# A change to a kernel

A Trainium2 kernel in Tile. Each change is traced through the code before it is run; then its result is given, and at the end why.

## The inputs

From the reference program:

~~~python
D_MODEL = 1024
BATCH = 1
SEQ = 256
DEPTH = 2
N_HEADS = 16
HEAD_DIM = D_MODEL // N_HEADS
ROPE_DIM = HEAD_DIM // 4
ROPE_THETA = 500000.0
ATTN_SCALE = HEAD_DIM ** -0.5
DILATED_PAIRS = ((128, 1), (512, 4), (2048, 16))
N_DIL = len(DILATED_PAIRS)
BAND_BLOCK = 128
MOBA_BLOCK = 256
MOBA_TOPK = 3
MOBA_QCHUNK = 128
D_FF = 2816
CONV_WIDTH = 3
RMS_EPS = 1e-6
N_LAYERS_A = (DEPTH + 1) // 2
N_LAYERS_B = DEPTH // 2
DEPTH_2 = 1
ATT_HEADS = 8
HEAD_DIM_2 = 64
D_ATT = ATT_HEADS * HEAD_DIM_2
Q_BLOCK = 128
ATT_SCALE = HEAD_DIM_2 ** -0.5
FORGET_BIAS_MEAN = 2.0
D_CONV = 256
CONV_WIDTH_2 = 31
POOL_WINDOWS = (2, 4, 8, 16)
N_POOL = len(POOL_WINDOWS)
POOL_GROUP = 64
D_POOL = N_POOL * POOL_GROUP
D_MIX = D_ATT + D_CONV + D_POOL
D_IN = 3 * D_ATT + ATT_HEADS + 2 * D_CONV + D_POOL
FFN_CONV_WIDTH = 3
EPS = 1e-6
NEG = -1e30
_drawn_inputs = setup_inputs
def setup_inputs(seed=0):
    out = dict(first_inputs(seed))
    for name, value in second_inputs(seed + 1).items():
        if name != "x":
            out[name + "_2"] = value
    return out
def setup_inputs(seed=0):
    import zlib
    import numpy as np
    out = dict(_drawn_inputs(seed))
    spreads = {}
    factors = {'b_q_norm': 3.173,
     'b_k_norm': 3.525,
     'ffn_conv_b': 4.743,
     'norm1_g_2': 5.416,
     'q_norm_g_2': 8.0,
     'k_norm_g_2': 8.0,
     'conv_dw_b_2': 6.513,
     'conv_ln_g_2': 33.474,
     'conv_ln_b_2': 34.803,
     'norm2_g_2': 5.31}
    for name, (base, spread) in spreads.items():
        noise = np.random.default_rng([zlib.crc32(name.encode()), seed]).standard_normal(out[name].shape)
        drawn = base * np.exp(spread * noise) if base else spread * noise
        out[name] = __import__('jax').numpy.asarray(drawn.astype(out[name].dtype))
    for name, factor in factors.items():
        out[name] = (out[name] * factor).astype(out[name].dtype)
    return out
~~~

## The kernel

This version passes the check below. Parts that the changes do not touch are left out, as marked.

~~~python
from contextlib import ExitStack
import concourse.bass as bass
import concourse.tile as tile
from concourse import mybir
from concourse._compat import with_exitstack
F32 = mybir.dt.float32
F32R = mybir.dt.float32r
AF = mybir.ActivationFunctionType
ALU = mybir.AluOpType
AX = mybir.AxisListType
PSUM = bass.MemoryType.PSUM
P = 128
S = 256
D = 1024
KT = 8
HD = 64
DFF = 2816
NPAIR = DFF // P
CH = 2048
PAD = 30
BIG = 1.0e30
EPS = 1e-6
def layout():
    o, n = {}, 0
    for name, w in (
        ("g_attn0", 8), ("qkA", 6), ("qkB", 2), ("qkC", 2), ("ropeg", 128), ("early", 0),
        ("g_ffn0", 8), ("g_attn1", 8), ("g_ffn1", 8), ("g_n1", 8), ("g_n2", 8),
        ("ffn0", NPAIR * 8), ("ffn1", NPAIR * 8), ("ffn2", NPAIR * 6),
        ("dw", 62), ("dwb", 2), ("lng", 2), ("lnb", 2), ("psc", 2), ("bf", 1),
    ):
        o[name] = n
        n += w
    o["n"] = n
    c, m = {}, 0
    for name, w in (
        ("ident", 128), ("csA", 48), ("csB", 48), ("early", 0), ("maskA", 1024), ("maskB", 384),
        ("inv", 512), ("tri", 128),
    ):
        c[name] = m
        m += w
    c["n"] = m
    return o, c
# ... lines 43 to 66 left out
):
    nc = tc.nc
    V, A, G, T = nc.vector, nc.scalar, nc.gpsimd, nc.tensor
    VO, CO = layout()
    ctx.enter_context(tc.manual_schedule(engines={mybir.EngineType.PE}))
    one = ctx.enter_context(tc.tile_pool(name="one", bufs=1))
    wp = ctx.enter_context(tc.tile_pool(name="wp", bufs=4))
    qkvp = ctx.enter_context(tc.tile_pool(name="qkvp", bufs=2))
    tp = ctx.enter_context(tc.tile_pool(name="tp", bufs=2))
    sm = ctx.enter_context(tc.tile_pool(name="sm", bufs=4))
    pmm = ctx.enter_context(tc.tile_pool(name="pmm", bufs=4, space=PSUM))
    pb = ctx.enter_context(tc.tile_pool(name="pb", bufs=4, space=PSUM))
    def mm_bank(name):
        return pmm.tile([P, 2, 256], F32, tag="mm", name=name)
    def b_bank(name):
        return pb.tile([P, 512], F32, tag="b", name=name)
    def t2k(name):
        return tp.tile([P, 512], F32, tag="t2k", name=name, bufs=8)
    cst = one.tile([P, CO["n"]], F32, name="cst", tag="cst")
    vec = one.tile([P, VO["n"]], F32, name="vec", tag="vec")
    x = one.tile([P, KT, S], F32, name="x", tag="x")
    xh = one.tile([P, KT, S], F32R, name="xh", tag="xh")
    xl = one.tile([P, KT, S], F32R, name="xl", tag="xl")
    HC = CH // 2
    def halves(c):
        return [c[:, :HC], c[:, HC:]]
    def paired(cs):
        (a, b), (c, d) = halves(cs[0]), halves(cs[1])
        return [[a, c, b, d]] + [halves(c) for c in cs[2:]]
    def flat(ls):
        return [u for l in ls for u in l]
    LAG = 3
    def ffn_units(up, down):
        ups = paired([up[i] for i in range(NPAIR)])
        dns = flat([halves(down[i]) for i in range(NPAIR // 2)])
        r, n = list(ups[0]), 0
        for i in range(2, NPAIR):
            r += ups[i - 1]
            if i >= LAG:
                r.append(dns[i - LAG])
        return r + dns[NPAIR - LAG :]
# ... lines 108 to 117 left out
    NU = len(units)
    raws, parts = {}, {}
    state = {"load": 0, "split": 0, "next": 0}
    def pieces(i):
        return [(q * HC // 2, (q + 1) * HC // 2) for q in range(2)] if i < 2 else [(0, HC)]
    def load_to(n):
        while state["load"] < min(n, NU):
            i = state["load"]
            r = wp.tile([P, HC], F32, tag="raw", name=f"raw{i}", bufs=4)
            src = units[i]
            for q, (c0, c1) in enumerate(pieces(i)):
                nc.sync.dma_start(r[:, c0:c1], src[:, c0:c1])
                if i < 2:
                    k = 4 * i + 2 * q
                    nc.sync.dma_start(x[:, k : k + 2], xp[:, k : k + 2])
            raws[i] = r
            state["load"] += 1
    def split_to(n):
        while state["split"] < min(n, NU):
            i = state["split"]
            load_to(i + 1)
            r = raws.pop(i)
            hi = wp.tile([P, HC], F32R, tag="hi", name=f"hi{i}", bufs=7)
            lo = wp.tile([P, HC], F32R, tag="lo", name=f"lo{i}", bufs=7)
            for c0, c1 in pieces(i):
                A.activation(hi[:, c0:c1], r[:, c0:c1], AF.Copy)
                V.tensor_sub(lo[:, c0:c1], r[:, c0:c1], hi[:, c0:c1])
            parts[i] = (hi, lo)
            state["split"] += 1
    AHEAD = 3
    def next_half():
        i = state["next"]
        state["next"] += 1
        split_to(i + 1 + AHEAD)
        load_to(i + 1 + AHEAD + 3)
        return parts.pop(i)
    VE, CE = VO["early"], CO["early"]
# ... lines 155 to 157 left out
    load_to(4)
    def vcol(name, i=0):
        return vec[:, VO[name] + i : VO[name] + i + 1]
    def cpart(name, w, off=0):
        return cst[:, CO[name] + off : CO[name] + off + w]
    ident = cpart("ident", P)
    ones = one.tile([P, P], F32, name="ones", tag="ones")
    G.memset(ones, 1.0)
    epst = one.tile([P, 1], F32, name="epst", tag="epst")
    G.memset(epst, EPS)
    us = []
    for i in range(3):
        u = one.tile([P, 2, PAD + S], F32, name=f"u{i}", tag=f"u{i}")
        G.memset(u[:, :, 0:PAD], 0.0)
        us.append(u)
    gq = one.tile([P, 10], F32, name="gq", tag="gq")
    V.tensor_scalar(gq, vec[:, VO["qkA"] : VO["qkA"] + 10], -0.125, None, op0=ALU.mult)
    def rope_tables(csname, gi, name):
        cs = cpart(csname, 48).rearrange("p (a t f) -> p a t f", a=3, t=2)
        g = vec[:, VO["ropeg"] + gi * 16 : VO["ropeg"] + gi * 16 + 16]
        cg = one.tile([P, 2, 16], F32, name=f"cg{name}", tag=f"cg{name}")
        sg = one.tile([P, 2, 16], F32, name=f"sg{name}", tag=f"sg{name}")
        for h in range(2):
            gb = g[:, None, h * 8 : h * 8 + 8].to_broadcast([P, 2, 8])
            G.tensor_tensor(cg[:, :, h * 8 : h * 8 + 8], cs[:, 0], gb, op=ALU.mult)
            o = 1 - h
            G.tensor_tensor(sg[:, :, o * 8 : o * 8 + 8], cs[:, 1 + h], gb, op=ALU.mult)
        return cg, sg
    tables = [None]
    def ln_exp_set(after):
        with tc.issue_after(after.ins):
            tables[0] = A.preload_act_table_set("natural_log_exp_and_others")
    def act_le(*a, **k):
        with tc.issue_after(tables[0].ins):
            return A.activation(*a, **k)
    def split_x(k0, gname):
        for k in (k0, k0 + 1):
            A.activation(xh[:, k], x[:, k], AF.Copy, scale=vcol(gname, k))
            V.scalar_tensor_tensor(
                xl[:, k], x[:, k], vcol(gname, k), xh[:, k], op0=ALU.mult, op1=ALU.subtract
            )
    def square_x(k0, gname, sst):
        src = x[:, k0 : k0 + 2].rearrange("p a b -> p (a b)")
        if k0 == 0:
            A.activation(sst, src, AF.Square)
        else:
            sq = t2k(f"sq_{gname}_{k0}")
            A.activation(sq, src, AF.Square)
            G.tensor_tensor(sst, sst, sq, op=ALU.add)
    def evac_x(accs, gname, sst):
        for m in range(4):
            xs = x[:, 2 * m : 2 * m + 2]
            V.tensor_tensor(xs, accs[m], xs, op=ALU.add)
            split_x(2 * m, gname)
            square_x(2 * m, gname, sst)
    def new_sst(name):
        return sm.tile([P, 512], F32, tag="sst", name=name, bufs=1)
    def rstd_feature(sst, name):
        ps = b_bank(f"rs_{name}")
        for h in range(2):
            T.matmul(ps[:, :S], ones, sst[:, h * S : (h + 1) * S], start=h == 0, stop=h == 1)
        r = one.tile([P, S], F32, tag="rstd", name=f"rstd_{name}")
        act_le(r, ps[:, :S], AF.Ln, scale=1.0 / D, bias=epst)
        act_le(r, r, AF.Exp, scale=-0.5)
        return r
    def rstd_token(sst, name):
        ps = b_bank(f"rt_{name}")
        for t in range(2):
            for h in range(2):
                T.matmul(
                    ps[:, t : t + 1],
                    sst[:, h * S + t * P : h * S + (t + 1) * P],
                    ones[:, 0:1],
                    start=h == 0,
                    stop=h == 1,
                )
        ev = sm.tile([P, 2], F32, tag="ev", name=f"ev_{name}")
        r = sm.tile([P, 2], F32, tag="rt", name=f"rtt_{name}")
        act_le(r, ps[:, 0:2], AF.Ln, scale=1.0 / D, bias=epst)
        V.tensor_scalar(ev, ps[:, 0:2], EPS / D, EPS * EPS, op0=ALU.mult, op1=ALU.add)
        act_le(r, r, AF.Exp, scale=-0.5)
        return ev, r
    class Chunk:
        def __init__(self, name, token):
            self.token, self.n, self.k, self.part = token, 0, 0, None
            self.ps = mm_bank(name) if token else b_bank(name).rearrange("p (j s) -> p j s", j=2)
        def run(self, k1):
            while self.k < k1:
                k = self.k
                self.k += 1
                if k % 4 == 0:
                    self.part = [
                        y.rearrange("p (k c) -> p k c", k=4)
                        if self.token
                        else y.rearrange("p (k j c) -> p k j c", k=4, j=2)
                        for y in next_half()
                    ]
                h, l = (y[:, k % 4] for y in self.part)
                for j in range(2):
                    if self.token:
                        a, b = xh[:, k, j * P : (j + 1) * P], xl[:, k, j * P : (j + 1) * P]
                        ops = ((a, h), (a, l), (b, h))
                    else:
                        ops = ((h[:, j], xh[:, k]), (h[:, j], xl[:, k]), (l[:, j], xh[:, k]))
                    for w, r in ops:
                        T.matmul(self.ps[:, j], w, r, start=self.n == 0, stop=self.n == 6 * KT - 1)
                        self.n += 1
    class Chunks:
        def __init__(self, name, token, n, stats=None, pair=True):
            self.name, self.token, self.n, self.i = name, token, n, 0
            self.open, self.stats, self.pair = [], stats, pair
        def chunk(self, i):
            c = Chunk(f"{self.name}{i}", self.token)
            c.run(4)
            sched.tick()
            c.run(KT)
            return c
        def next(self):
            i = self.i
            self.i += 1
            if i == 0:
                if self.pair:
                    self.open = [Chunk(f"{self.name}{j}", self.token) for j in range(2)]
                    for k in (4, 6, KT):
                        for c in self.open:
                            c.run(k)
                elif self.stats:
                    self.open = [self.chunk(j) for j in range(2)]
                if self.stats:
                    self.res = self.stats()
            if i < len(self.open):
                return self.open[i].ps
            return self.chunk(i).ps
    class Sched:
        def __init__(self):
            self.now, self.q = 0, []
        def at(self, d, f):
            self.q.append((self.now + d, f))
        def tick(self):
            self.now += 1
            due = [e for e in self.q if e[0] <= self.now]
            self.q = [e for e in self.q if e[0] > self.now]
            for _, f in sorted(due, key=lambda e: e[0]):
                f()
        def drain(self):
            while self.q:
                self.tick()
    sched = Sched()
    def hl_tiles(name):
        hh = tp.tile([P, S], F32R, tag="hh", name=f"hh_{name}", bufs=9)
        hl = tp.tile([P, S], F32R, tag="hl", name=f"hl_{name}", bufs=9)
        return hh, hl
    class Back:
        def __init__(self, name, n):
            self.name, self.n, self.done, self.accs = name, n, 0, None
        def feed(self, *tiles):
            if self.accs is None:
                self.accs = [mm_bank(f"{self.name}_acc{m}") for m in range(4)]
            i = self.done
            parts = [next_half() for _ in tiles]
            for m in range(8):
                c = slice(m * P, (m + 1) * P)
                for d, ((hh, hl), (hi, lo)) in enumerate(zip(tiles, parts)):
                    for q, (l, r) in enumerate(((hi[:, c], hh), (hi[:, c], hl), (lo[:, c], hh))):
                        T.matmul(
                            self.accs[m // 2][:, m % 2], l, r,
                            start=i == 0 and d == 0 and m % 2 == 0 and q == 0,
                            stop=i + d == self.n - 1 and m % 2 == 1 and q == 2,
                        )
            self.done += len(tiles)
    def ffn(name, rstd, vname, bias):
        back = Back(name, NPAIR)
        ups = Chunks(f"{name}_up", False, NPAIR, rstd)
        ready = []
        ncol = 4 if bias else 3
        for i in range(NPAIR):
            ps = ups.next()
            rs = ups.res
            u = us[i % 3]
            V.tensor_tensor(u[:, :, PAD:], ps, rs[:, None, :].to_broadcast([P, 2, S]), op=ALU.mult)
            c = t2k(f"{name}_c{i}").rearrange("p (j s) -> p j s", j=2)
            for j in range(2):
                w = lambda q: vcol(vname, (i * 2 + j) * ncol + q)
                if bias:
                    A.activation(c[:, j], u[:, j, PAD:], AF.Identity, scale=w(2), bias=w(3))
                else:
                    A.activation(c[:, j], u[:, j, PAD:], AF.Copy, scale=w(2))
                for tap in (1, 0):
                    V.scalar_tensor_tensor(
                        c[:, j], u[:, j, PAD - 2 + tap : PAD - 2 + tap + S], w(tap), c[:, j], op0=ALU.mult, op1=ALU.add
                    )
            silu = A.activation(c[:, 0], c[:, 0], AF.Silu)
            V.tensor_tensor(c[:, 0], c[:, 0], c[:, 1], op=ALU.mult)
            hh, hl = hl_tiles(f"{name}{i}")
            A.activation(hh, c[:, 0], AF.Copy)
            V.tensor_sub(hl, c[:, 0], hh)
            ready.append((hh, hl))
            if i >= LAG:
                back.feed(ready[i - LAG])
        if name != "f2":
            ln_exp_set(silu)
        for i in range(NPAIR - LAG, NPAIR - 2):
            back.feed(ready[i])
        back.feed(*ready[NPAIR - 2 :])
        return back.accs
    def qk_post(ps, ev, cgsg, gvec, name):
        sq = t2k(f"sq_{name}")
        A.activation(sq, ps.rearrange("p a b -> p (a b)"), AF.Square)
        ss = sm.tile([P, 2, 4], F32, tag="ss", name=f"ss_{name}")
        V.tensor_reduce(ss.rearrange("p a b -> p (a b)"), sq.rearrange("p (h d) -> p h d", d=HD), axis=AX.X, op=ALU.add)
        V.scalar_tensor_tensor(
            ss, ss, 1.0 / HD, ev[:, :, None].to_broadcast([P, 2, 4]), op0=ALU.mult, op1=ALU.add
        )
        act_le(ss, ss, AF.Ln)
        act_le(ss, ss, AF.Exp, scale=-0.5)
        qn = t2k(f"qn_{name}")
        q4 = qn.rearrange("p (t h d) -> p t h d", t=2, h=4)
        V.tensor_tensor(
            q4, ps.rearrange("p t (h d) -> p t h d", h=4),
            ss[:, :, :, None].to_broadcast([P, 2, 4, HD]), op=ALU.mult,
        )
        cg, sg = cgsg
        t1 = sm.tile([P, 2, 4, 16], F32, tag="t1", name=f"t1_{name}", bufs=2)
        t2 = sm.tile([P, 2, 4, 16], F32, tag="t2", name=f"t2_{name}", bufs=2)
        G.tensor_tensor(t1, q4[:, :, :, 0:16], cg[:, :, None, :].to_broadcast([P, 2, 4, 16]), op=ALU.mult)
        for h in range(2):
            o = 1 - h
            G.tensor_tensor(
                t2[:, :, :, h * 8 : h * 8 + 8], q4[:, :, :, o * 8 : o * 8 + 8],
                sg[:, :, None, h * 8 : h * 8 + 8].to_broadcast([P, 2, 4, 8]), op=ALU.mult,
            )
        G.tensor_tensor(q4[:, :, :, 0:16], t1, t2, op=ALU.add)
        return qn
    def qk_tile(ps, ev, cgsg, gvec, name, tag, wait=3):
        qn = qk_post(ps, ev, cgsg, gvec, name)
        r = qkvp.tile([P, 2, S], F32, tag=tag, name=f"T_{name}")
        def go():
            tps = b_bank(f"tp_{name}").rearrange("p (a s) -> p a s", a=2)
            for t in range(2):
                for pr in range(2):
                    T.transpose(
                        tps[:, pr, t * P : (t + 1) * P],
                        qn[:, t * 256 + pr * P : t * 256 + (pr + 1) * P], ident,
                    )
            A.activation(r, tps, AF.Copy, scale=gvec)
        sched.at(wait, go)
        return r
    def v_tile(ps, rt, name, tag):
        r = qkvp.tile([P, 2, S], F32, tag=tag, name=f"V_{name}")
        for t in range(2):
            A.activation(r[:, t], ps[:, t], AF.Copy, scale=rt[:, t : t + 1])
        return r
    def softmax_part(sp, mask, w, den, p_out, name):
        s = t2k(f"s_{name}")
        mn = sm.tile([P, 1], F32, tag="mn", name=f"mn_{name}", bufs=6)
        V.tensor_tensor_reduce(
            out=s[:, :w], in0=sp, in1=mask, scale=1.0, scalar=3.0e38, op0=ALU.add, op1=ALU.min, accum_out=mn
        )
        act_le(p_out, s[:, :w], AF.Exp, scale=-1.0, bias=mn, accum_out=den)
    def pair_out(osb, name, permuted, sink):
        tps = b_bank(f"ot_{name}")
        for t in range(2):
            T.transpose(tps[:, t * P : (t + 1) * P], osb[:, t], ident)
        hh, hl = hl_tiles(name)
        if permuted:
            for t in range(2):
                src = tps[:, t * P : (t + 1) * P].rearrange("p (a b l) -> p a b l", a=2, b=4)
                dh, dl = (
                    y.rearrange("p (l b j a) -> p j a b l", l=16, b=4, j=2)[:, t] for y in (hh, hl)
                )
                A.activation(dh, src, AF.Copy)
                V.tensor_tensor(dl, src, dh, op=ALU.subtract)
        else:
            A.activation(hh, tps[:, :S], AF.Copy)
            V.tensor_tensor(hl, tps[:, :S], hh, op=ALU.subtract)
        sink.append((hh, hl))
    def dilated_heads(qT, kT, vv, hg, sink, start, step):
        maskA = [cpart("maskA", 512, 512 * t) for t in range(2)]
        units = [(pr, h, t) for pr in range(2) for h in range(2) for t in range(2)]
        live = {}
        def first(u):
            pr, h, t = u
            nm = f"A{hg}_{pr}{h}{t}"
            b = slice(h * HD, (h + 1) * HD)
            ts = slice(t * P, (t + 1) * P)
            sp = b_bank(f"sp_{nm}")
            T.matmul(sp[:, 0:256], qT[0][b, pr, ts], kT[0][b, pr, :], start=True, stop=True)
            T.matmul(sp[:, 256:384], qT[1][b, pr, ts], kT[1][b, pr, ts], start=True, stop=True)
            T.matmul(sp[:, 384:512], qT[2][b, pr, ts], kT[2][b, pr, ts], start=True, stop=True)
            p = t2k(f"p_{nm}")
            den = sm.tile([P, 1], F32, tag="den", name=f"den_{nm}", bufs=6)
            softmax_part(sp, maskA[t], 512, den, p, nm)
            V.reciprocal(den, den)
            live[u] = (p, den)
            sched.at(1, lambda: second(u))
        def second(u):
            pr, h, t = u
            nm = f"A{hg}_{pr}{h}{t}"
            p, den = live.pop(u)
            pps = b_bank(f"pps_{nm}")
            for j in range(4):
                T.transpose(pps[:, j * P : (j + 1) * P], p[:, j * P : (j + 1) * P], ident)
            pt = t2k(f"pt_{nm}")
            A.activation(pt, pps, AF.Copy)
            sched.at(1, lambda: third(u, pt, den))
        def third(u, pt, den):
            pr, h, t = u
# ... lines 465 to 470 left out
            if (h, t) == (0, 0):
                live["osb", pr] = sm.tile([P, 2, P], F32, tag="osb", name=f"osb_A{hg}_{pr}", bufs=3)
# ... lines 473 to 478 left out
    def causal_heads(qh, kh, vt, hg, L, sink, start, step):
        maskB = cpart("maskB", 384)
        live = {}
        def first(h):
            nm = f"{L}{hg}_{h}"
            sp = b_bank(f"sp_{nm}")
            T.matmul(sp[:, 0:128], qh(h, 0, P), kh(h, 0, P), start=True, stop=True)
            T.matmul(sp[:, 128:384], qh(h, P, S), kh(h, 0, S), start=True, stop=True)
            p = t2k(f"p_{nm}")
            den = sm.tile([P, 2], F32, tag="den2", name=f"den_{nm}", bufs=4)
            softmax_part(sp[:, 0:128], maskB[:, 0:128], 128, den[:, 0:1], p[:, 0:128], nm + "a")
            softmax_part(sp[:, 128:384], maskB[:, 128:384], 256, den[:, 1:2], p[:, 128:384], nm + "b")
            V.reciprocal(den, den)
            live[h] = (p, den)
            sched.at(1, lambda: second(h))
        def second(h):
            nm = f"{L}{hg}_{h}"
            p, den = live.pop(h)
            pps = b_bank(f"pps_{nm}")
            for j in range(3):
                T.transpose(pps[:, j * P : (j + 1) * P], p[:, j * P : (j + 1) * P], ident)
            pt = t2k(f"pt_{nm}")
            A.activation(pt[:, :384], pps[:, :384], AF.Copy)
            sched.at(1, lambda: third(h, pt, den))
        def third(h, pt, den):
            nm = f"{L}{hg}_{h}"
            c = slice(h * HD, (h + 1) * HD)
            ops = b_bank(f"o_{nm}")
            T.matmul(ops[:, 0:HD], pt[:, 0:P], vt[:, 0, c], start=True, stop=True)
            T.matmul(ops[:, HD : 2 * HD], pt[:, P : 2 * P], vt[:, 0, c], start=True, stop=False)
            T.matmul(ops[:, HD : 2 * HD], pt[:, 2 * P : 3 * P], vt[:, 1, c], start=False, stop=True)
            pr = h // 2
            if h % 2 == 0:
                live["osb", pr] = sm.tile([P, 2, P], F32, tag="osb", name=f"osb_{L}{hg}_{pr}", bufs=3)
            osb = live["osb", pr]
            V.tensor_tensor(
                osb[:, :, (h % 2) * HD : (h % 2 + 1) * HD],
                ops[:, : 2 * HD].rearrange("p (t d) -> p t d", t=2),
                den[:, :, None].to_broadcast([P, 2, HD]), op=ALU.mult,
            )
            if h % 2 == 1:
                sched.at(1, lambda: pair_out(osb, f"{L}{hg}_{pr}", False, sink))
        for h in range(4):
            sched.at(start + h * step, lambda h=h: first(h))
    tables[0] = A.preload_act_table_set("natural_log_exp_and_others")
    sst = new_sst("sstA")
# ... lines 525 to 529 left out
    for m in range(4):
        square_x(2 * m, "g_attn0", sst)
    ropeA, ropeB = {}, []
    attA = []
    qkv = Chunks("qkvA", True, 36, lambda: rstd_token(sst, "A"), False)
    for hg in range(4):
        qT, kT, vv = [None] * 3, [None] * 3, [None] * 3
        for j in range(9):
            ps = qkv.next()
            ev, rt = qkv.res
            if hg == 0 and j == 6:
                nc.sync.dma_start(cst[:, CE:], consts[:, CE:])
            if hg == 1 and j == 4:
                nc.sync.dma_start(vec[:, VE:], vecs[:, VE:])
            if hg == 2 and j == 0:
                nc.sync.dma_start(x, xn)
                ropeB += [rope_tables("csB", 6 + i, f"B{i}") for i in range(2)]
            if j < 6:
                g, isk = j // 2, j % 2
                if hg == 0:
                    i = isk * 3 + g
                    ropeA[i] = rope_tables("csA", i, f"A{i}")
                nm = f"A{hg}_{g}_{isk}"
                gv = vcol("qkA", 3 + g) if isk else gq[:, g : g + 1]
                r = qk_tile(ps, ev, ropeA[isk * 3 + g], gv, nm, f"qk{j}", 5 if hg == 0 and j < 2 else 3)
                (kT if isk else qT)[g] = r
            else:
                vv[j - 6] = v_tile(ps, rt, f"A{hg}_{j - 6}", f"v{j - 6}")
            sched.tick()
        dilated_heads(qT, kT, vv, hg, attA, 1, 1 if hg == 3 else 2)
    def tail(back, plan, tiles):
        for c in plan:
            if c == "t":
                sched.tick()
            else:
                back.feed(tiles()[c])
    back = Back("oA", 8)
    tail(back, ["t", 0, "t", 1, "t", 2, "t", "t", 3, "t", "t", 4, "t", "t", 5, "t", "t"], lambda: attA)
    sched.drain()
    back.feed(*attA[6:])
    sst = new_sst("sstF0")
    evac_x(back.accs, "g_ffn0", sst)
    accs = ffn("f0", lambda: rstd_feature(sst, "f0"), "ffn0", True)
    sst2 = new_sst("sstB")
    evac_x(accs, "g_attn1", sst2)
    attB = []
    qkv = Chunks("qkvB", True, 12, lambda: rstd_token(sst2, "B"))
    for hg in range(4):
        t3 = [None] * 3
        for j in range(3):
            ps = qkv.next()
            ev, rt = qkv.res
            if j < 2:
                gv = vcol("qkB", 1) if j else gq[:, 6:7]
                t3[j] = qk_tile(ps, ev, ropeB[j], gv, f"B{hg}_{j}", f"qk{j}", 5 if hg == 0 else 3)
            else:
                t3[2] = v_tile(ps, rt, f"B{hg}", "v0")
            sched.tick()
        def sel(tl):
            return lambda h, t0, t1: tl[(h % 2) * HD : (h % 2 + 1) * HD, h // 2, t0:t1]
        causal_heads(sel(t3[0]), sel(t3[1]), t3[2], hg, "B", attB, 3, 1)
    back = Back("oB", 8)
    tail(back, ["t", 0, "t", 1, "t", "t", 2, "t", 3, "t", 4, "t", 5, "t", "t"], lambda: attB)
    sched.drain()
    back.feed(*attB[6:])
    sst3 = new_sst("sstF1")
    evac_x(back.accs, "g_ffn1", sst3)
    accs = ffn("f1", lambda: rstd_feature(sst3, "f1"), "ffn1", True)
    sst4 = new_sst("sstC")
    evac_x(accs, "g_n1", sst4)
    fgw = sm.tile([P, KT, 8], F32, tag="fgw", name="fgw", bufs=1)
    nc.sync.dma_start(fgw, wfg)
    pw = tp.tile([P, 2, 256], F32, tag="t2k", name="pw", bufs=8)
    nc.sync.dma_start(pw, pww)
    pls = sm.tile([P, 2, P], F32, tag="osb", name="pls", bufs=3)
# ... lines 605 to 609 left out
            )
    fgh = sm.tile([P, KT * 8], F32R, tag="fgh", name="fgh", bufs=1)
    fgl = sm.tile([P, KT * 8], F32R, tag="fgl", name="fgl", bufs=1)
    A.activation(fgh, fgw.rearrange("p a b -> p (a b)"), AF.Copy)
    V.tensor_sub(fgl, fgw.rearrange("p a b -> p (a b)"), fgh)
    hc, pu, s2 = us
    cin = Chunks("cin", False, 3, lambda: rstd_feature(sst4, "C"))
    for t in range(2):
        ps = cin.next()
        rs = cin.res
        sgm = t2k(f"sgm{t}").rearrange("p (j s) -> p j s", j=2)
        V.tensor_tensor(sgm, ps, rs[:, None, :].to_broadcast([P, 2, S]), op=ALU.mult)
        sig = A.activation(sgm[:, 1], sgm[:, 1], AF.Sigmoid)
        V.tensor_tensor(hc[:, t, PAD:], sgm[:, 0], sgm[:, 1], op=ALU.mult)
    ln_exp_set(sig)
    pps = cin.next()
    V.tensor_tensor(pu[:, :, PAD:], pps, rs[:, None, :].to_broadcast([P, 2, S]), op=ALU.mult)
    fps = b_bank("fps")
    n = 0
    for k in range(KT):
# ... lines 630 to 633 left out
    fg = sm.tile([8, S], F32, tag="fg", name="fg", bufs=1)
    fa = sm.tile([8, S], F32, tag="fa", name="fa", bufs=1)
    V.tensor_tensor(fg, fps[:8, :S], rs[:8], op=ALU.mult)
    V.tensor_scalar(fg, fg, vcol("bf")[:8], None, op0=ALU.add)
    V.tensor_scalar(fa, fg, -1.0, None, op0=ALU.mult)
    V.tensor_tensor(fa, fa, fg, op=ALU.min)
    act_le(fa, fa, AF.Exp)
    act_le(fa, fa, AF.Ln, bias=1.0)
    V.tensor_scalar(fg, fg, 0.0, None, op0=ALU.min)
    V.tensor_sub(fg, fg, fa)
    fts = b_bank("fts")
    for t in range(2):
        T.transpose(fts[:, t * 8 : t * 8 + 8], fg[:, t * P : (t + 1) * P], ident[:8, :8])
    lf = sm.tile([P, 2, 8], F32, tag="lf", name="lf", bufs=1)
    V.tensor_copy(lf, fts[:, :16].rearrange("p (t h) -> p t h", t=2))
    cps = b_bank("cps")
    tri = cpart("tri", P)
    T.matmul(cps[:, 0:8], tri, lf[:, 0], start=True, stop=True)
    T.matmul(cps[:, 8:16], ones, lf[:, 0], start=True, stop=False)
    T.matmul(cps[:, 8:16], tri, lf[:, 1], start=False, stop=True)
    cum = sm.tile([P, 2, 8], F32, tag="cum", name="cum", bufs=1)
    V.tensor_copy(cum, cps[:, :16].rearrange("p (t h) -> p t h", t=2))
    ev, rt = rstd_token(sst4, "C")
    ca = t2k("ca").rearrange("p (j s) -> p j s", j=2)
    def conv_taps(j0, j1):
        for j in range(j0, j1):
            for t in range(2):
                w = vcol("dw", t * 31 + j)
                if j == 0:
                    V.tensor_scalar(ca[:, t], hc[:, t, 0:S], w, vcol("dwb", t), op0=ALU.mult, op1=ALU.add)
                else:
                    V.scalar_tensor_tensor(
                        ca[:, t], hc[:, t, j : j + S], w, ca[:, t], op0=ALU.mult, op1=ALU.add
                    )
    mixes = {}
    def pooling():
        PADP = PAD
        G.tensor_tensor(s2[:, :, PADP:], pu[:, :, PADP:], pu[:, :, PADP - 1 : -1], op=ALU.add)
        d = t2k("pd").rearrange("p (j s) -> p j s", j=2)
        G.tensor_copy(d[:HD, 0], s2[:HD, 0, PADP:])
        G.tensor_tensor(d[HD:, 0], s2[HD:, 0, PADP:], s2[HD:, 0, PADP - 2 : -2], op=ALU.add)
        s4 = sm.tile([P, S + PADP], F32, tag="s4", name="s4", bufs=1)
        G.memset(s4[:, :PADP], 0.0)
        G.tensor_tensor(s4[:, PADP:], s2[:, 1, PADP:], s2[:, 1, PADP - 2 : -2], op=ALU.add)
        s8 = sm.tile([P, S + PADP], F32, tag="s8", name="s8", bufs=1)
        G.memset(s8[:, :PADP], 0.0)
        G.tensor_tensor(s8[:, PADP:], s4[:, PADP:], s4[:, PADP - 4 : -4], op=ALU.add)
        G.tensor_copy(d[:HD, 1], s8[:HD, PADP:])
        G.tensor_tensor(d[HD:, 1], s8[HD:, PADP:], s8[HD:, PADP - 8 : -8], op=ALU.add)
        G.tensor_tensor(d, d, cpart("inv", 512).rearrange("p (j s) -> p j s", j=2), op=ALU.mult)
        G.tensor_tensor(d, d, pu[:, :, PADP:], op=ALU.subtract)
        for t in range(2):
            yp = b_bank(f"yp{t}")
            T.matmul(yp[:, :S], pls[:, t], d[:, t], start=True, stop=True)
            y = sm.tile([P, S], F32, tag="osb", name=f"y{t}", bufs=3)
            A.activation(y, yp[:, :S], AF.Copy, scale=vcol("psc", t))
            hh, hl = hl_tiles(f"pl{t}")
            A.activation(hh, y, AF.Copy)
            V.tensor_sub(hl, y, hh)
            mixes[6 + t] = (hh, hl)
    def conv_norm():
        mp = b_bank("mp")
        for t in range(2):
            T.matmul(mp[:, :S], ones, ca[:, t], start=t == 0, stop=t == 1)
        mu = sm.tile([P, S], F32, tag="osb", name="mu", bufs=3)
        A.activation(mu, mp[:, :S], AF.Copy, scale=1.0 / 256)
        V.tensor_tensor(ca, ca, mu[:, None, :].to_broadcast([P, 2, S]), op=ALU.subtract)
        sq = t2k("csq")
        A.activation(sq, ca, AF.Square)
        vp = b_bank("vp")
        for t in range(2):
            T.matmul(vp[:, :S], ones, sq[:, t * S : (t + 1) * S], start=t == 0, stop=t == 1)
        rv = sm.tile([P, S], F32, tag="osb", name="rv", bufs=3)
        act_le(rv, vp[:, :S], AF.Ln, scale=1.0 / 256, bias=epst)
        act_le(rv, rv, AF.Exp, scale=-0.5)
        V.tensor_tensor(ca, ca, rv[:, None, :].to_broadcast([P, 2, S]), op=ALU.mult)
        for t in range(2):
            silu = A.activation(ca[:, t], ca[:, t], AF.Silu, scale=vcol("lng", t), bias=vcol("lnb", t))
        ln_exp_set(silu)
        for m in range(2):
            yp = b_bank(f"cp{m}")
            for k in range(2):
                T.matmul(yp[:, :S], pw[:, k, m * P : (m + 1) * P], ca[:, k], start=k == 0, stop=k == 1)
            hh, hl = hl_tiles(f"cv{m}")
            A.activation(hh, yp[:, :S], AF.Copy)
            V.tensor_tensor(hl, yp[:, :S], hh, op=ALU.subtract)
            mixes[4 + m] = (hh, hl)
    def qkc(ps, gvec, hg, isk):
        nm = f"C{hg}_{isk}"
        sq = t2k(f"sq_{nm}")
        A.activation(sq, ps.rearrange("p a b -> p (a b)"), AF.Square)
        ss = sm.tile([P, 2, 4], F32, tag="ss", name=f"ss_{nm}")
        V.tensor_reduce(ss.rearrange("p a b -> p (a b)"), sq.rearrange("p (h d) -> p h d", d=HD), axis=AX.X, op=ALU.add)
        V.scalar_tensor_tensor(
            ss, ss, 1.0 / HD, ev[:, :, None].to_broadcast([P, 2, 4]), op0=ALU.mult, op1=ALU.add
        )
        act_le(ss, ss, AF.Ln)
        act_le(ss, ss, AF.Exp, scale=-0.5)
        qn = sm.tile([P, 2, 4, HD + 2], F32, tag="qnc", name=f"qn_{nm}", bufs=2)
        V.tensor_tensor(
            qn[:, :, :, :HD], ps.rearrange("p t (h d) -> p t h d", h=4),
            ss[:, :, :, None].to_broadcast([P, 2, 4, HD]), op=ALU.mult,
        )
        cu = cum[:, :, hg * 4 : hg * 4 + 4]
        if isk:
            V.tensor_scalar(qn[:, :, :, HD], cu, -1.0, None, op0=ALU.mult)
            V.memset(qn[:, :, :, HD + 1], 1.0)
        else:
            V.memset(qn[:, :, :, HD], -1.0)
            V.tensor_scalar(qn[:, :, :, HD + 1], cu, -1.0, None, op0=ALU.mult)
        r = [qkvp.tile([P, 2, S], F32, tag=f"qk{2 * isk + i}", name=f"T_{nm}{i}") for i in range(2)]
        def go(t):
            tps = b_bank(f"tp_{nm}{t}").rearrange("p (h s) -> p h s", h=4)
            for h in range(4):
                T.transpose(tps[: HD + 2, h], qn[:, t, h], ident)
            for i in range(2):
                A.activation(
                    r[i][: HD + 2, :, t * P : (t + 1) * P], tps[: HD + 2, 2 * i : 2 * i + 2],
                    AF.Copy, scale=gvec[: HD + 2],
                )
        sched.at(2, lambda: go(0))
        sched.at(3, lambda: go(1))
        return r
    gqc = one.tile([P, 1], F32, name="gqc", tag="gqc")
    G.memset(gqc, 1.0)
    V.tensor_scalar(gqc[:HD], vec[:HD, VO["qkC"] : VO["qkC"] + 1], -0.125, None, op0=ALU.mult)
    attC = []
    qkv = Chunks("qkvC", True, 6, None, False)
    for hg in range(2):
        t3 = [None] * 3
        for j in range(3):
            ps = qkv.next()
            if j < 2:
                t3[j] = qkc(ps, vcol("qkC", 1) if j else gqc, hg, j)
            else:
                t3[2] = v_tile(ps, rt, f"C{hg}", "v0")
            if hg == 0:
                conv_taps(j * 7, j * 7 + 7)
                if j == 0:
                    pooling()
            else:
                conv_taps(21 + j * 4, min(31, 25 + j * 4))
            sched.tick()
        def selc(tl):
            return lambda h, t0, t1: tl[h // 2][: HD + 2, h % 2, t0:t1]
        causal_heads(selc(t3[0]), selc(t3[1]), t3[2], hg, "C", attC, 3, 1)
    back = Back("oC", 8)
    sched.tick()
    sched.tick()
    conv_norm()
    order = lambda: [mixes[6], mixes[7], mixes.get(4), mixes.get(5), *attC]
    tail(back, [0, "t", 1, "t", 2, "t", 3, "t", "t", 4, "t", 5, "t", "t"], order)
    sched.drain()
    back.feed(*attC[2:])
    sst5 = new_sst("sstF2")
    evac_x(back.accs, "g_n2", sst5)
    accs = ffn("f2", lambda: rstd_feature(sst5, "f2"), "ffn2", False)
    for m in range(4):
        xs = x[:, 2 * m : 2 * m + 2]
        V.tensor_tensor(xs, accs[m], xs, op=ALU.add)
        nc.sync.dma_start(out[:, 2 * m : 2 * m + 2], xs)
_ORDER = [
# ... lines 796 to 798 left out
def _arrays(inp):
# ... lines 800 to 807 left out
    def cols(w, lists):
        w3 = w.reshape(KT, P, w.shape[1])
        return np.ascontiguousarray(
            np.stack([
                np.concatenate([w3[:, :, a : a + n] for a, n in c], 2).transpose(1, 0, 2).reshape(P, -1)
                for c in lists
            ])
        )
    def rows(w):
        n = w.shape[0] // (2 * P)
        return np.ascontiguousarray(w.reshape(n, 2, P, D).transpose(0, 2, 1, 3).reshape(n, P, CH))
    def up(w):
        return cols(w, [[(i * P, P), (DFF + i * P, P)] for i in range(NPAIR)])
# ... lines 821 to 825 left out
    for hg in range(4):
# ... lines 827 to 846 left out
    VO, CO = layout()
    vec = np.zeros((P, VO["n"]), f32)
    def put(name, a):
        vec[: a.shape[0], VO[name] : VO[name] + a.shape[1]] = a
# ... lines 851 to 862 left out
    def heads(g, rope):
        c = np.ones((2, HD), f32)
        a = 16 if rope else 0
        c[:, a:] = g[a:]
        return c.reshape(P)
# ... lines 868 to 885 left out
    def cput(name, a):
        cst[:, CO[name] : CO[name] + a.shape[1]] = a
# ... lines 888 to 900 left out
    tri = np.where(np.arange(P)[None] <= q, f32(0), big)
# ... lines 902 to 914 left out
def kernel(**inputs):
# ... lines 916 to 923 left out
    for name in _ORDER:
        a = packed[name]
        arrays[f"in_{name}_dram"] = a
        args.append(
            nc.dram_tensor(f"in_{name}_dram", a.shape, _mybir.dt.from_np(a.dtype), kind="ExternalInput").ap()
        )
    args.append(
        nc.dram_tensor("out_0_dram", (P, KT, S), _mybir.dt.float32, kind="ExternalOutput").ap()
# ... lines 932 to 938 left out
~~~

## The check

Each version is built for the chip and then run in the instruction-level simulator with its race detector on. The run must end, and the outputs must be finite and agree with the reference within bounds. A version can fail by a data race, a semaphore race, a deadlock, NaN or inf, wrong values, a read of memory that it has not written, or a refusal by the build. The simulator fills memory that was never written with NaN and refuses most reads of bytes that still belong to an earlier tile. Tile gives a tile its slot at its first write; tiles of one tag take their slots in the order in which the code first writes them, while other ready work may be reordered; a deadlock over slots is found when the kernel is built.

## Change 1, to the kernel above

~~~diff
--- before.py
+++ after.py
@@ -18,6 +18,7 @@
 NPAIR = DFF // P
 CH = 2048
 PAD = 30
+URGENT = 250
 BIG = 1.0e30
 EPS = 1e-6
 def layout():
@@ -187,15 +188,22 @@
     def ln_exp_set(after):
         with tc.issue_after(after.ins):
             tables[0] = A.preload_act_table_set("natural_log_exp_and_others")
+    def urgent(f):
+        def g(*a, **k):
+            with tc.high_priority(offset=URGENT):
+                return f(*a, **k)
+        return g
     def act_le(*a, **k):
         with tc.issue_after(tables[0].ins):
             return A.activation(*a, **k)
+    @urgent
     def split_x(k0, gname):
         for k in (k0, k0 + 1):
             A.activation(xh[:, k], x[:, k], AF.Copy, scale=vcol(gname, k))
             V.scalar_tensor_tensor(
                 xl[:, k], x[:, k], vcol(gname, k), xh[:, k], op0=ALU.mult, op1=ALU.subtract
             )
+    @urgent
     def square_x(k0, gname, sst):
         src = x[:, k0 : k0 + 2].rearrange("p a b -> p (a b)")
         if k0 == 0:
@@ -212,6 +220,7 @@
             square_x(2 * m, gname, sst)
     def new_sst(name):
         return sm.tile([P, 512], F32, tag="sst", name=name, bufs=1)
+    @urgent
     def rstd_feature(sst, name):
         ps = b_bank(f"rs_{name}")
         for h in range(2):
@@ -220,6 +229,7 @@
         act_le(r, ps[:, :S], AF.Ln, scale=1.0 / D, bias=epst)
         act_le(r, r, AF.Exp, scale=-0.5)
         return r
+    @urgent
     def rstd_token(sst, name):
         ps = b_bank(f"rt_{name}")
         for t in range(2):
@@ -360,6 +370,7 @@
             back.feed(ready[i])
         back.feed(*ready[NPAIR - 2 :])
         return back.accs
+    @urgent
     def qk_post(ps, ev, cgsg, gvec, name):
         sq = t2k(f"sq_{name}")
         A.activation(sq, ps.rearrange("p a b -> p (a b)"), AF.Square)
@@ -402,11 +413,13 @@
             A.activation(r, tps, AF.Copy, scale=gvec)
         sched.at(wait, go)
         return r
+    @urgent
     def v_tile(ps, rt, name, tag):
         r = qkvp.tile([P, 2, S], F32, tag=tag, name=f"V_{name}")
         for t in range(2):
             A.activation(r[:, t], ps[:, t], AF.Copy, scale=rt[:, t : t + 1])
         return r
+    @urgent
     def softmax_part(sp, mask, w, den, p_out, name):
         s = t2k(f"s_{name}")
         mn = sm.tile([P, 1], F32, tag="mn", name=f"mn_{name}", bufs=6)
@@ -414,6 +427,7 @@
             out=s[:, :w], in0=sp, in1=mask, scale=1.0, scalar=3.0e38, op0=ALU.add, op1=ALU.min, accum_out=mn
         )
         act_le(p_out, s[:, :w], AF.Exp, scale=-1.0, bias=mn, accum_out=den)
+    @urgent
     def pair_out(osb, name, permuted, sink):
         tps = b_bank(f"ot_{name}")
         for t in range(2):
@@ -551,7 +565,7 @@
                     ropeA[i] = rope_tables("csA", i, f"A{i}")
                 nm = f"A{hg}_{g}_{isk}"
                 gv = vcol("qkA", 3 + g) if isk else gq[:, g : g + 1]
-                r = qk_tile(ps, ev, ropeA[isk * 3 + g], gv, nm, f"qk{j}", 5 if hg == 0 and j < 2 else 3)
+                r = qk_tile(ps, ev, ropeA[isk * 3 + g], gv, nm, f"qk{j}", (6 if j < 2 else 5) if hg == 0 else 3)
                 (kT if isk else qT)[g] = r
             else:
                 vv[j - 6] = v_tile(ps, rt, f"A{hg}_{j - 6}", f"v{j - 6}")
@@ -613,10 +627,10 @@
     A.activation(fgh, fgw.rearrange("p a b -> p (a b)"), AF.Copy)
     V.tensor_sub(fgl, fgw.rearrange("p a b -> p (a b)"), fgh)
     hc, pu, s2 = us
-    cin = Chunks("cin", False, 3, lambda: rstd_feature(sst4, "C"))
+    cin = Chunks("cin", False, 3, lambda: (rstd_feature(sst4, "C"), rstd_token(sst4, "C")))
     for t in range(2):
         ps = cin.next()
-        rs = cin.res
+        rs, (ev, rt) = cin.res
         sgm = t2k(f"sgm{t}").rearrange("p (j s) -> p j s", j=2)
         V.tensor_tensor(sgm, ps, rs[:, None, :].to_broadcast([P, 2, S]), op=ALU.mult)
         sig = A.activation(sgm[:, 1], sgm[:, 1], AF.Sigmoid)
@@ -641,30 +655,40 @@
     act_le(fa, fa, AF.Ln, bias=1.0)
     V.tensor_scalar(fg, fg, 0.0, None, op0=ALU.min)
     V.tensor_sub(fg, fg, fa)
-    fts = b_bank("fts")
-    for t in range(2):
-        T.transpose(fts[:, t * 8 : t * 8 + 8], fg[:, t * P : (t + 1) * P], ident[:8, :8])
     lf = sm.tile([P, 2, 8], F32, tag="lf", name="lf", bufs=1)
-    V.tensor_copy(lf, fts[:, :16].rearrange("p (t h) -> p t h", t=2))
-    cps = b_bank("cps")
-    tri = cpart("tri", P)
-    T.matmul(cps[:, 0:8], tri, lf[:, 0], start=True, stop=True)
-    T.matmul(cps[:, 8:16], ones, lf[:, 0], start=True, stop=False)
-    T.matmul(cps[:, 8:16], tri, lf[:, 1], start=False, stop=True)
     cum = sm.tile([P, 2, 8], F32, tag="cum", name="cum", bufs=1)
-    V.tensor_copy(cum, cps[:, :16].rearrange("p (t h) -> p t h", t=2))
-    ev, rt = rstd_token(sst4, "C")
+    @urgent
+    def forget_transposed():
+        fts = b_bank("fts")
+        for t in range(2):
+            T.transpose(fts[:, t * 8 : t * 8 + 8], fg[:, t * P : (t + 1) * P], ident[:8, :8])
+        V.tensor_copy(lf, fts[:, :16].rearrange("p (t h) -> p t h", t=2))
+    @urgent
+    def forget_cumulated():
+        cps = b_bank("cps")
+        tri = cpart("tri", P)
+        T.matmul(cps[:, 0:8], tri, lf[:, 0], start=True, stop=True)
+        T.matmul(cps[:, 8:16], ones, lf[:, 0], start=True, stop=False)
+        T.matmul(cps[:, 8:16], tri, lf[:, 1], start=False, stop=True)
+        V.tensor_copy(cum, cps[:, :16].rearrange("p (t h) -> p t h", t=2))
+    sched.at(1, forget_transposed)
+    sched.at(2, forget_cumulated)
     ca = t2k("ca").rearrange("p (j s) -> p j s", j=2)
+    cb = t2k("cb").rearrange("p (j s) -> p j s", j=2)
+    NV = 21
     def conv_taps(j0, j1):
         for j in range(j0, j1):
             for t in range(2):
                 w = vcol("dw", t * 31 + j)
+                src = hc[:, t, j : j + S]
                 if j == 0:
-                    V.tensor_scalar(ca[:, t], hc[:, t, 0:S], w, vcol("dwb", t), op0=ALU.mult, op1=ALU.add)
+                    V.tensor_scalar(ca[:, t], src, w, vcol("dwb", t), op0=ALU.mult, op1=ALU.add)
+                elif j < NV:
+                    V.scalar_tensor_tensor(ca[:, t], src, w, ca[:, t], op0=ALU.mult, op1=ALU.add)
+                elif j == NV:
+                    G.tensor_scalar(cb[:, t], src, w, 0.0, op0=ALU.mult, op1=ALU.add)
                 else:
-                    V.scalar_tensor_tensor(
-                        ca[:, t], hc[:, t, j : j + S], w, ca[:, t], op0=ALU.mult, op1=ALU.add
-                    )
+                    G.scalar_tensor_tensor(cb[:, t], src, w, cb[:, t], op0=ALU.mult, op1=ALU.add)
     mixes = {}
     def pooling():
         PADP = PAD
@@ -682,6 +706,8 @@
         G.tensor_tensor(d[HD:, 1], s8[HD:, PADP:], s8[HD:, PADP - 8 : -8], op=ALU.add)
         G.tensor_tensor(d, d, cpart("inv", 512).rearrange("p (j s) -> p j s", j=2), op=ALU.mult)
         G.tensor_tensor(d, d, pu[:, :, PADP:], op=ALU.subtract)
+        sched.at(8, lambda: pool_products(d))
+    def pool_products(d):
         for t in range(2):
             yp = b_bank(f"yp{t}")
             T.matmul(yp[:, :S], pls[:, t], d[:, t], start=True, stop=True)
@@ -691,7 +717,12 @@
             A.activation(hh, y, AF.Copy)
             V.tensor_sub(hl, y, hh)
             mixes[6 + t] = (hh, hl)
-    def conv_norm():
+    @urgent
+    def conv_mean():
+        V.tensor_tensor(ca, ca, cb, op=ALU.add)
+        sched.at(1, conv_center)
+    @urgent
+    def conv_center():
         mp = b_bank("mp")
         for t in range(2):
             T.matmul(mp[:, :S], ones, ca[:, t], start=t == 0, stop=t == 1)
@@ -700,6 +731,9 @@
         V.tensor_tensor(ca, ca, mu[:, None, :].to_broadcast([P, 2, S]), op=ALU.subtract)
         sq = t2k("csq")
         A.activation(sq, ca, AF.Square)
+        sched.at(2, lambda: conv_scale(sq))
+    @urgent
+    def conv_scale(sq):
         vp = b_bank("vp")
         for t in range(2):
             T.matmul(vp[:, :S], ones, sq[:, t * S : (t + 1) * S], start=t == 0, stop=t == 1)
@@ -710,6 +744,9 @@
         for t in range(2):
             silu = A.activation(ca[:, t], ca[:, t], AF.Silu, scale=vcol("lng", t), bias=vcol("lnb", t))
         ln_exp_set(silu)
+        sched.at(2, conv_products)
+    @urgent
+    def conv_products():
         for m in range(2):
             yp = b_bank(f"cp{m}")
             for k in range(2):
@@ -718,6 +755,7 @@
             A.activation(hh, yp[:, :S], AF.Copy)
             V.tensor_tensor(hl, yp[:, :S], hh, op=ALU.subtract)
             mixes[4 + m] = (hh, hl)
+    @urgent
     def qkc(ps, gvec, hg, isk):
         nm = f"C{hg}_{isk}"
         sq = t2k(f"sq_{nm}")
@@ -735,14 +773,12 @@
             ss[:, :, :, None].to_broadcast([P, 2, 4, HD]), op=ALU.mult,
         )
         cu = cum[:, :, hg * 4 : hg * 4 + 4]
-        if isk:
-            V.tensor_scalar(qn[:, :, :, HD], cu, -1.0, None, op0=ALU.mult)
-            V.memset(qn[:, :, :, HD + 1], 1.0)
-        else:
-            V.memset(qn[:, :, :, HD], -1.0)
-            V.tensor_scalar(qn[:, :, :, HD + 1], cu, -1.0, None, op0=ALU.mult)
+        G.memset(qn[:, :, :, HD + isk], 1.0 if isk else -1.0)
         r = [qkvp.tile([P, 2, S], F32, tag=f"qk{2 * isk + i}", name=f"T_{nm}{i}") for i in range(2)]
+        @urgent
         def go(t):
+            if t == 0:
+                V.tensor_scalar(qn[:, :, :, HD + 1 - isk], cu, -1.0, None, op0=ALU.mult)
             tps = b_bank(f"tp_{nm}{t}").rearrange("p (h s) -> p h s", h=4)
             for h in range(4):
                 T.transpose(tps[: HD + 2, h], qn[:, t, h], ident)
@@ -751,8 +787,8 @@
                     r[i][: HD + 2, :, t * P : (t + 1) * P], tps[: HD + 2, 2 * i : 2 * i + 2],
                     AF.Copy, scale=gvec[: HD + 2],
                 )
-        sched.at(2, lambda: go(0))
-        sched.at(3, lambda: go(1))
+        sched.at(3, lambda: go(0))
+        sched.at(4, lambda: go(1))
         return r
     gqc = one.tile([P, 1], F32, name="gqc", tag="gqc")
     G.memset(gqc, 1.0)
@@ -768,19 +804,17 @@
             else:
                 t3[2] = v_tile(ps, rt, f"C{hg}", "v0")
             if hg == 0:
-                conv_taps(j * 7, j * 7 + 7)
                 if j == 0:
                     pooling()
-            else:
-                conv_taps(21 + j * 4, min(31, 25 + j * 4))
+                    conv_taps(NV, 31)
+                conv_taps(j * 7, j * 7 + 7)
+            elif j == 1:
+                conv_mean()
             sched.tick()
         def selc(tl):
             return lambda h, t0, t1: tl[h // 2][: HD + 2, h % 2, t0:t1]
         causal_heads(selc(t3[0]), selc(t3[1]), t3[2], hg, "C", attC, 3, 1)
     back = Back("oC", 8)
-    sched.tick()
-    sched.tick()
-    conv_norm()
     order = lambda: [mixes[6], mixes[7], mixes.get(4), mixes.get(5), *attC]
     tail(back, [0, "t", 1, "t", 2, "t", 3, "t", "t", 4, "t", 5, "t", "t"], order)
     sched.drain()
~~~

### Trace

1. Hunks in order.
 - `URGENT = 250`, `urgent(f)`: runs a helper inside `tc.high_priority(offset=URGENT)`.
 - The decorator goes on `split_x`, `square_x`, `rstd_feature`, `rstd_token`, `qk_post`, `v_tile`, `softmax_part`, `pair_out`, `qkc`, the `go` inside `qkc` and new helpers. It alters priority only.
 - qkvA: `go` waits 6 or 5 instead of 5 or 3 for `hg == 0`; `t2k` is held longer.
 - cin: the stats lambda also calls `rstd_token(sst4, "C")`; one more `b` bank.
 - Forget gate: `fts` and `cps` work moves to ticks +1 and +2, writing `lf` and `cum`.
 - Taps 21..30 move to GpSimd in `cb` (tag `t2k`).
 - Pooling matmuls move to tick +8; `conv_norm` is cut into four scheduled pieces.
 - `qkc`: constant column by `G.memset`, cum column in `go(0)`; `go` at +3 and +4.
 - The hg loop: `conv_taps(NV, 31)`, then 0..20, and `conv_mean()` at hg 1, j 1; two ticks are dropped.

2. Priority. Can a raised priority let an instruction pass its producer or take a slot out of turn? Tile records RAW, WAR and WAW dependencies and emits the semaphores; tiles of one tag are still first written in code order. PE is under `manual_schedule`, so its order stays that of the code. `act_le` keeps its `issue_after(tables[0].ins)`. Each decorated function returns through `return f(*a, **k)`, so `r`, `ev, r` and `qn` still reach their callers.

3. qkvA, `hg == 0`. `next()` opens two chunks, each with a tick: now = 2. j=0 sets go at 8, then now 3; j=1 at 9, now 4. j=2 is reached at 5 with go at 10; j=3 at 7 with 12; j=4 at 9 with 14; j=5 at 11 with 16. j=8 ends at 18, and `dilated_heads(..., 1, ...)` starts later than 16, so every transposed tile is written before it is read. Slots of `t2k` at j=3: qn0, qn1, qn2, sq, qn3, five of 8. Each later group still uses 3.

4. cin banks. `b` has 4 bufs. cin0 and cin1 are open, `rs_C` is the third and `rt_C` the fourth. Does chunk 2 find one? `rs_C` and `rt_C` are read by ACT and VectorE inside the helpers, with no need of a later bank, and `V.tensor_tensor(sgm, ps, ...)` frees cin0. Four fit. `rs, (ev, rt) = cin.res` matches the pair, and `qkc` closes over the same `ev`. The sigmoid and Ln/Exp are in different sets; the Trainium skill's ScalarE page says the compiler's pass places a load before each activation that needs one.

5. Ticks in stage C, with now = 0 where `sched.at(1, forget_transposed)` stands. `qkvC` has no pair and no stats, so each `next()` ticks once and the loop ticks once more.
 - hg0 j0: now 1, `fts` and `lf` written; qkc go at 4 and 5; pool_products at 9; now 2, `cum` written.
 - j1: now 3, go at 6 and 7; now 4, go(0) of q reads `cu`.
 - j2: now 5, 6. First heads at 9..12.
 - hg1 j0: 7 runs k go(1); new go at 10, 11; now 8.
 - j1: 9 runs pool_products and first(0); go at 12, 13; conv_mean, with conv_center at 10.
 - j2: 11, then 12, where conv_scale runs; conv_products at 14. Heads of hg1 at 15..18.
 Is `cum` read before it is written? The only read is at tick 4, after the write at 2.

6. Columns of `qn`. isk=1: memset 1.0 in column 65, `-cum` in column 64. isk=0: memset -1.0 in 64, `-cum` in 65. These are the old values. `go(0)` fills the cum column before both t are transposed. Tag `qnc` has 2 bufs: the third tile (tick 7) follows the first's last read at 5, and the fourth (tick 9) follows the second's at 7. hg1's k finishes at 13, before first at 15.

7. Tail. Feed 0 needs `mixes[6]`: made at tick 9, with now 12. Then 13, feed 1 with `mixes[7]`; 14 runs conv_products; feed 2 takes `mixes.get(4)`, not None. 15, feed 3. 16, 17, feed 4 takes attC[0] (third(1) at 12, pair_out at 13). 18, feed 5 takes attC[1] (pair_out at 15). The drain gives two more, so `attC[2:]` is two and done = 8. `next_half` calls keep their order.

8. Tag `t2k`, 8 bufs. Do `pw`, `ca`, `cb`, `d` and `csq` starve the heads? Code order of first writes: pw, sgm0, sgm1, sq, d, cb, ca. Until tick 9, four are held, plus one sq. At 9, pool_products was queued first and frees `d`; first(0) then brings s, p, s, giving 6 with pw, ca, cb. conv_mean frees `cb`. At 10: pw, ca, p0, s, p1, s; then pt0, then csq, 8 even with both s counted. At 11: pw, ca, csq, pt0, p1 and s, p2, s make 8; each s is released by its Exp, needing nothing later, before pt1. Tick 12 has the same shape, and csq ends there. No slot is asked of a tile whose last use comes later in the code.

9. Tag `osb`, 3 bufs: pls until 9, with y0 and y1; then mu at 10, osb C0_0 from 11 to 13, rv at 12, osb C0_1 from 13 to 15. At most three live together. `hh`/`hl` with 9 hold four mix pairs and the few attention pairs.

10. Taps. `conv_taps(21, 31)` begins with j == NV, so `G.tensor_scalar(cb[:, t], src, w, 0.0, ...)` writes all 256 columns of both t before any read of `cb`. Last read is `hc[:, t, 30:286]`, width PAD + S = 286, in bounds. 0..6, 7..13, 14..20 go to `ca`; the bias is added once. `V.tensor_tensor(ca, ca, cb)` joins 31 taps, issued at tick 9 after the last j=2 tap of hg0.

11. Are the new GpSimd operands legal? hc, vec and cb are all SBUF; GpSimd never sees PSUM here. The skill's GPSIMD page calls elementwise work slower there, not refused; whether `scalar_tensor_tensor` exists for that engine the Trainium skill does not say. The in-place chain over one partition range stays within each Q7 core's own partitions, and Tile adds the waits.

12. Space: `cb` sits in an existing `t2k` slot and no new tag is made. `third` and `dilated_heads` are partly left out, but unchanged. The riskiest new access is the read of `cu` in `go(0)`, closed by `sched.at(2, forget_cumulated)` against `sched.at(3, lambda: go(0))` made at now 1; the next is slot pressure on `t2k`, closed by step 8. The remaining doubt is the GpSimd fused instruction. The forecast is that the version passes.

Verdict before the run: it passes the check (chance of passing: 82 in 100).

### Result

The version was refused by the build.

~~~text
ValueError: I-10834: Engine Pool is invalid for TensorScalarPtr instruction. Must be DVE. A scalar_tensor_tensor runs only on the Vector engine (DVE), and the compiler refuses the program. Use nc.vector.scalar_tensor_tensor
  line 968, in kernel: kernel_body(tc, *args)
  line 809, in kernel_body: conv_taps(NV, 31)
  line 691, in conv_taps: G.scalar_tensor_tensor(cb[:, t], src, w, cb[:, t], op0=ALU.mult, op1=ALU.add)
~~~

## Trying a fix

Step 11 of the trace left open whether `scalar_tensor_tensor` exists for GpSimd, and the build answers it: I-10834 says that Pool is invalid for TensorScalarPtr and must be DVE. `conv_taps(NV, 31)` reaches it at j = 22, since j = 21 takes `G.tensor_scalar`. A repair can supply a separate product and sum on GpSimd.

~~~diff
--- before.py
+++ after.py
@@ -677,4 +677,5 @@
     cb = t2k("cb").rearrange("p (j s) -> p j s", j=2)
     NV = 21
+    prod = new_sst("prod").rearrange("p (j s) -> p j s", j=2)
     def conv_taps(j0, j1):
         for j in range(j0, j1):
@@ -689,5 +690,6 @@
                     G.tensor_scalar(cb[:, t], src, w, 0.0, op0=ALU.mult, op1=ALU.add)
                 else:
-                    G.scalar_tensor_tensor(cb[:, t], src, w, cb[:, t], op0=ALU.mult, op1=ALU.add)
+                    G.tensor_scalar(prod[:, t], src, w, 0.0, op0=ALU.mult, op1=ALU.add)
+                    G.tensor_tensor(cb[:, t], cb[:, t], prod[:, t], op=ALU.add)
     mixes = {}
     def pooling():
~~~

Both replacing forms already occur on GpSimd: line 691 was reached past the `G.tensor_scalar` of j = 21. `prod` takes the one `sst` slot, so no space is added: `sst4` is last read by the cin stats, and `sst5` is first written after `conv_mean` has consumed `cb`. Remaining risks are a later refusal of the GpSimd `tensor_scalar` with a pointer scalar, and a slot or ordering fault in the rescheduled stage C that the early stop hid. Chance of passing: 83 in 100.

The patched version passed the check.

The run confirms that `G.tensor_scalar` into `prod` plus `G.tensor_tensor` builds and gives right values in the simulator, with no deadlock over the `sst` slot; the patched version was not run on a chip. The patch cures the fault and keeps taps 21..30 on GpSimd. The split into a product and a sum is needed only because these taps stay on GpSimd; the message itself names the other repair, the fused form on `nc.vector`. It gives up the fused form: taps 22..30 now take two GpSimd instructions for each t, and their products reuse one `prod`. The code shows no other place to mend.

## Why change 1 failed

The deciding rule comes from the message: a `scalar_tensor_tensor` runs only on the Vector engine, whatever memory its operands lie in. Before the change, each printed `scalar_tensor_tensor`, those of the taps included, was issued on `V`; what `G` ran in the printed lines was memset, `tensor_copy` and `tensor_tensor`.

On a chip. The build refuses this version, so no program exists and nothing reaches a chip.

The trace in hindsight. Step 11 went wrong. It found no answer to whether GpSimd has the fused operation and went on as if silence were permission; step 12 then counted it only as a "remaining doubt". The printed code held evidence: each `scalar_tensor_tensor` shown is on `V`, even in `qk_post`, which puts a later add on `G`, while `G` in the kernel before the change runs only memset, `tensor_copy` and `tensor_tensor`. That made refusal a leading candidate, though not a proof. The patched version passed with the rest of the change in place.

Four smaller statements are inexact, and none of them changes the outcome. Step 1 says that `conv_norm` is cut into four scheduled pieces; `conv_mean` is called directly, and only `conv_center`, `conv_scale` and `conv_products` are scheduled. Step 5 calls the read of `cum` at tick 4 the only one; that is the first of four, since `go(0)` reads `cu` at ticks 4, 6, 10 and 12, all after the write at tick 2. Step 7 says that the drain gives two more attention pairs; the first `pair_out` of hg1 runs at tick 19, inside the tail's last two ticks, and only the second, at 21, is left to the drain, so `attC[2:]` is still two. Step 8 leaves out the `sq` that hg1's k writes after first(0) at tick 9; with pw, ca, cb, s, p and s it makes seven of 8.

To carry over. When a change moves an instruction to another engine, check that this engine accepts that very operation; here a fused `scalar_tensor_tensor` on GpSimd, not issued there in the printed lines of the passing kernel, was refused.
